# A change to a kernel

A Trainium2 kernel in raw Bass. Each change is traced through the code before it is run; then its result is given, and at the end why.

## The inputs

From the reference program:

~~~python
D_MODEL = 2048
BATCH = 1
SEQ = 256
DEPTH = 1
MEM_LEN = 256
MLA_HEADS = 8
MLA_NOPE_DIM = 128
MLA_ROPE_DIM = 64
MLA_QK_DIM = MLA_NOPE_DIM + MLA_ROPE_DIM
MLA_V_DIM = 128
MLA_Q_RANK = 512
MLA_KV_RANK = 256
SB_HEADS = 8
SB_HEAD_DIM = 128
MLA_OUT = MLA_HEADS * MLA_V_DIM
SB_OUT = SB_HEADS * SB_HEAD_DIM
D_MIX = MLA_OUT + SB_OUT
IN_SPLITS = (MLA_Q_RANK,
             MLA_Q_RANK + MLA_KV_RANK,
             MLA_Q_RANK + MLA_KV_RANK + MLA_ROPE_DIM,
             MLA_Q_RANK + MLA_KV_RANK + MLA_ROPE_DIM + SB_OUT,
             MLA_Q_RANK + MLA_KV_RANK + MLA_ROPE_DIM + 2 * SB_OUT)
IN_COLS = MLA_Q_RANK + MLA_KV_RANK + MLA_ROPE_DIM + 3 * SB_OUT
MEM_HEADS = 4
MEM_HEAD_DIM = 128
N_GROUPS = 4
EXPERTS_PER_GROUP = 8
N_EXPERTS = N_GROUPS * EXPERTS_PER_GROUP
TOP_K = 2
D_EXPERT = 512
Q_BLOCK = 128
ROPE_THETA = 10000.0
EPS = 1e-6
kernel_name = "hymba_mla_stickbreaking_hiermoe_block"
~~~

The reference program's inputs, by name, type and shape:

~~~text
x: float32 [1, 256, 2048]
mem: float32 [1, 256, 2048]
positions: int32 [1, 256]
norm_mix: float32 [1, 2048]
w_in: float32 [1, 2048, 3904]
norm_q_lat: float32 [1, 512]
w_q_b: float32 [1, 512, 1536]
norm_kv_lat: float32 [1, 256]
w_kv_b: float32 [1, 256, 2048]
norm_mla_out: float32 [1, 1024]
norm_sb_out: float32 [1, 1024]
w_out: float32 [1, 2048, 2048]
norm_mem_x: float32 [1, 2048]
norm_mem_src: float32 [1, 2048]
w_mem_q: float32 [1, 2048, 512]
w_mem_kv: float32 [1, 2048, 1024]
w_mem_o: float32 [1, 512, 2048]
norm_ffn: float32 [1, 2048]
w_group: float32 [1, 2048, 4]
b_group: float32 [1, 4]
w_expert_router: float32 [1, 2048, 32]
b_expert: float32 [1, 32]
w_gate: float32 [1, 32, 2048, 512]
w_up: float32 [1, 32, 2048, 512]
w_down: float32 [1, 32, 512, 2048]
norm_final: float32 [2048]
~~~

## The kernel

This version passes the check below. Parts that the changes do not touch are left out, as marked.

~~~python
from contextlib import ExitStack
import concourse.bass as bass
from concourse import mybir
F32 = mybir.dt.float32
F32R = mybir.dt.float32r
I32 = mybir.dt.int32
U32 = mybir.dt.uint32
ALU = mybir.AluOpType
ACT = mybir.ActivationFunctionType
AX = mybir.AxisListType.X
P = 128
SEQ, D = 256, 2048
TT = SEQ // P
KD = D // P
Q_RANK, KV_RANK, ROPE = 512, 256, 64
HEADS, HD = 8, 128
MEM_HEADS = 4
GROUPS, PER_GROUP = 4, 8
EXPERTS = GROUPS * PER_GROUP
FE = 512
# ... lines 21 to 26 stand in the diff
SC_MLA = float(HD + ROPE) ** -0.5
SC_SB = float(HD) ** -0.5
BLK = 3 * P
RING = 4
BY_GAIN = 3
X_PARTS = 4
# ... lines 33 to 35 left out
UK = 2
UN = 512
Q_LAT, KV_LAT, SB_Q, SB_K, SB_V, Q_PE, Q_NOPE, K_NOPE, V_MLA = 0, 1, 2, 4, 6, 8, 9, 11, 13
MEM_K, MEM_V, W_OUT, MEM_Q, MEM_O, CHUNKS = 15, 16, 17, 25, 26, 30
def chunk_tiles(c):
    if Q_PE <= c < K_NOPE:
        return Q_RANK // P
    if K_NOPE <= c < MEM_K:
        return KV_RANK // P
    if W_OUT <= c < MEM_Q:
        return HEADS
    return MEM_HEADS if c >= MEM_O else KD
def chunk_cols(c):
    return KV_RANK + ROPE if c == KV_LAT else UN
UNITS = []
# ... lines 51 to 55 left out
POS = {unit: n for n, unit in enumerate(UNITS)}
START = [POS[(c, 0)] for c in range(CHUNKS)]
DONE = [POS[(c, chunk_tiles(c) // UK - 1)] + 1 for c in range(CHUNKS)]
LATENT = [(c, i) for c in range(Q_PE, MEM_K) for i in range(chunk_tiles(c) // UK)]
MEM_UNITS = [(c, i) for c in (MEM_K, MEM_V) for i in range(KD // UK)]
OUT_PAIRS = [0, 1, 4, 2, 5, 6, 3, 7]
# ... lines 62 to 68 stand in the diff
    SPLIT0[_name] = _n
    _n += _k
SPLIT_K = dict(SPLITS)
SPLIT_BANK = []
# ... lines 73 to 78 left out
def layer(nc, x, mem, positions, norm_mix, w_in, norm_q_lat, w_q_b, norm_kv_lat, w_kv_b,
# ... lines 80 to 84 left out
    def S(name):
        if name not in sems:
            sems[name] = ctx.enter_context(nc.semaphore(name))
        return sems[name]
    with ctx:
        base = nc.sbuf_base + (-nc.sbuf_base) % 64
        at = [base]
        limit = nc.sbuf_usable_end
        def place(name, shape, dt=F32, offset=None):
            size = 4
            for s in shape[1:]:
                size *= s
            if offset is None:
                offset = at[0]
                at[0] += size + (-size) % 64
            assert offset + size <= limit, (name, offset + size, limit)
            return nc.alloc_sbuf_tensor_at(name, shape, dt, offset=offset)
        x_res = place("x_res", [P, TT, D])
        a_hi_at = at[0]
        a_hi = place("a_hi", [P, KD, SEQ], F32R)
# ... lines 105 to 108 left out
        w_hi = place("w_hi", [P, RING, UK, UN], F32R)
        w_lo = place("w_lo", [P, RING, UK, UN], F32R)
        nat = place("nat", [P, 2, TT, UN])
        km_at = at[0]
        km_t = place("km_t", [P, MEM_HEADS, SEQ])
        v_mem = place("v_mem", [P, TT, UN])
        ident = place("ident", [P, P])
# ... lines 116 to 121 stand in the diff
        before = sb_mask[:, 0:P]
        g_nat_at = at[0]
        g_nat = place("g_nat", [86, P])
        g_t = place("g_t", [P, 86])
        g_ffn = place("g_ffn", [P, KD])
        sums = place("sums", [P, 16])
# ... lines 128 to 133 stand in the diff
        rel = place("rel", [P, 2, TT])
        chunk_ss = place("chunk_ss", [P, TT, 4])
# ... lines 136 to 159 left out
        gu = [place("gu0", [P, 2, 2, KD // 2, FE], offset=e_at),
              place("gu1", [P, 2, 2, KD // 2, FE], offset=w_at)]
        down0 = place("down0", [P, 2, D], offset=e_at + 4 * 16 * 1024)
        down1 = place("down1", [P, 2, D], offset=a_lo_at)
        a2_hi = place("a2_hi", [P, KD, SEQ], F32R, offset=e_at)
        a2_lo = place("a2_lo", [P, KD, SEQ], F32R, offset=e_at + 16 * 1024)
# ... lines 166 to 171 left out
        sb_m = place("sb_m", [P, BLK])
        row_m = place("row_m", [P, HEADS, TT])
# ... lines 174 to 181 stand in the diff
        h_t = place("h_t", [P, 2, 4, SEQ], offset=a_hi_at + 4096)
        junk1 = place("junk1", [P, UN], offset=e_at + 40 * 1024)
        junk2 = place("junk2", [P, UN], offset=a_hi_at + 12 * 1024)
        end_at = e_at + 80 * 1024
        w_r = place("w_r", [P, KD, 36], offset=end_at)
        b_r = place("b_r", [P, 36], offset=end_at + 2304)
        rt = place("rt", [P, 800], offset=end_at + 2496)
# ... lines 189 to 194 stand in the diff
        hot_f = place("hot_f", [P, 2, TT, SLOTS], offset=above_at)
        turned_6 = place("turned_6", [P, TT + 1, P], offset=mla_mask_at)
        comb = place("comb", [P, TT, NJ, SLOTS], offset=end_at + 6144)
# ... lines 198 to 204 left out
        h_nat = place("h_nat", [P, TT, KD, P], offset=a_hi_at)
        ps = [ctx.enter_context(nc.psum_tensor(f"ps{i}", [P, 512], F32)) for i in range(8)]
# ... lines 207 to 233 left out
        def chunk_out(c):
            if c in BY_VECTOR:
                return S("chunk_added"), BY_VECTOR.index(c) + 1
            return S("chunk_copied"), sum(1 for d in range(c + 1) if d not in BY_VECTOR)
# ... lines 238 to 251 left out
        qm_t = qsb_t
        bank0 = {}
# ... lines 254 to 263 left out
        def acc_bank(c):
            if c in (MEM_K, MEM_V):
                return 2
            return 2 * ((c - W_OUT) % 2) if c >= W_OUT else 2 * (c % 2)
        def bank_user(c):
            return {MEM_K: V_MLA, MEM_V: MEM_K, W_OUT: V_MLA + 1, W_OUT + 1: MEM_V}.get(c, c - 2)
        SS_MEM, SS_X, SS_Q, SS_KV, SS_A, SS_B, SS_X1, SS_X2, = range(0, 16, 2)
        block = ctx.enter_context(nc.Block())
        @block.sync
        def _(sp):
            def load_small():
# ... lines 275 to 282 left out
                sp.dma_start(g_ffn[:, :], norm_ffn[0].rearrange("(p k) -> p k", k=KD)).then_inc(
                    S("ffn_gain_loaded"), 16)
            for u, (c, i) in enumerate(UNITS):
# ... lines 286 to 291 left out
                if u >= RING:
                    sp.wait_ge(S("w_split"), u - RING + 1)
                dst = w_raw[:, u % RING, :, 0:chunk_cols(c)]
                (src,) = unit_src(c, i)
                if len(src.shape) == 4:
                    for k in range(UK):
                        sp.dma_start(dst[:, k, :].rearrange("p (h c) -> p h c", h=src.shape[2]),
# ... lines 299 to 312 stand in the diff
            def load_down(e, used=None):
                wd = w_down[0, e].rearrange("(j p) d -> p j d", p=P)
                for b, dst in enumerate((down0, down1)):
                    if used is not None:
                        sp.wait_ge(S(f"down_used{b}"), used)
                    for jj in range(2):
# ... lines 319 to 333 stand in the diff
            load_down(AHEAD, AHEAD)
            with sp.Fori(0, (EXPERTS - AHEAD - 1) // 2) as i:
# ... lines 336 to 339 left out
            sp.wait_ge(S("routed"), 1)
# ... lines 341 to 363 left out
        def _(pe):
# ... lines 365 to 389 left out
            def project_units(c, units, a0=0, hi=a_hi, lo=a_lo):
                kn, n = chunk_tiles(c), chunk_cols(c)
                acc = [ps[acc_bank(c) + t] for t in range(TT)]
                for i in units:
                    if i == 0 and c >= 2:
                        pe.wait_ge(*chunk_out(bank_user(c)))
                    u = POS[(c, i)]
                    pe.wait_ge(S("w_rounded"), u + 1)
                    pe.wait_ge(S("w_split"), u + 1)
                    for j in range(UK):
                        k = i * UK + j
                        for t in range(TT):
                            xh = hi[:, a0 + k, t * P:(t + 1) * P]
                            xl = lo[:, a0 + k, t * P:(t + 1) * P]
                            wh, wl = w_hi[:, u % RING, j, 0:n], w_lo[:, u % RING, j, 0:n]
                            pe.matmul(acc[t][:, 0:n], xh, wh, start=(k == 0), stop=False)
# ... lines 406 to 411 stand in the diff
                j = TURNED.index(c)
                if c in (KV_LAT, Q_PE):
                    pe.wait_ge(S("roped"), 1 if c == KV_LAT else 2)
                else:
                    pe.wait_ge(*chunk_out(c))
                for b in range(1 if c == KV_LAT else 2):
                    m = bank0[c] + b
                    bank = ps[turn_bank(m)]
                    if m >= 4:
                        pe.wait_ge(S("turn_copied"), turn_free(m))
# ... lines 422 to 564 left out
            for q in range(1, D // UN):
                project(W_OUT + 2 * q)
                pe.wait_ge(*chunk_out(W_OUT + 2 * q - 1))
                pe.wait_ge(S("turn_copied"), bank0[MEM_K] + 2)
                split_turn("memx", x_res, 4 * (q - 1), 4 * q)
                project(W_OUT + 2 * q + 1, a0=HEADS)
            pe.wait_ge(S("split_lo"), SPLIT0["memx"] + KD - 4)
# ... lines 572 to 615 stand in the diff
                    if q >= 1:
                        pe.wait_ge(S("h_copied"), 4 * q - 2 + 2 * b)
                    for i in range(2):
                        for t in range(TT):
                            k = 4 * q + 2 * b + i
                            mm = pe.transpose(ps[4 + b][:, i * SEQ + t * P:i * SEQ + (t + 1) * P],
                                              x_res[:, t, k * P:(k + 1) * P], ident[:, :])
                    mm.then_inc(S("h_turned"), 1)
            def router_logits(q):
                pe.wait_ge(S("h_copied"), 4 * q + 4)
                for i in range(4):
                    k = 4 * q + i
                    for t in range(TT):
                        mm = pe.matmul(ps[6 + t][:, 0:36], h_t[:, q % 2, i, t * P:(t + 1) * P],
# ... lines 630 to 645 stand in the diff
            pe.matmul(ps[2][:, 0:TT * EXPERTS], before, sel, start=True, stop=False)
            pe.matmul(ps[2][:, EXPERTS:TT * EXPERTS], ones[:, :], sel[:, 0:EXPERTS], start=False,
                      stop=True).then_inc(S("ranked"), 1)
            pe.matmul(ps[3][:, 0:EXPERTS], ones[:, :], sel[:, 0:EXPERTS], start=True, stop=False)
# ... lines 650 to 676 stand in the diff
                        mm = pe.matmul(
                            ps[5][j * SLOTS:(j + 1) * SLOTS, 0:2 * P].rearrange(
# ... lines 679 to 684 stand in the diff
                return pe.matmul(ps[g][:, :], turned_6[rows, t, :], y_sb[rows, :], start=True, stop=True)
            def expert(n, side, loads, m=None):
                for b in range(2):
                    if m is not None:
# ... lines 689 to 692 left out
                        for g in range(NJ):
                            mm = combine(b, g)
                        mm.then_inc(S("combined"), 1)
                    if b == 0:
# ... lines 697 to 703 stand in the diff
                pe.wait_ge(S("act_ready"), n + 1)
                if m is not None:
                    pe.wait_ge(S("bank6_copied"), n)
                for t in range(TT):
                    mm = pe.transpose(ps[6][:, t * P:(t + 1) * P],
                                      comb[:, t].rearrange("p g s -> p (g s)"), ident[:, :])
                pe.transpose(ps[6][:, TT * P:(TT + 1) * P], act[:, :], ident[:, :]).then_inc(
# ... lines 711 to 728 left out
            def last_expert(n, loads, m):
# ... lines 730 to 749 left out
                pe.transpose(ps[6][:, TT * P:(TT + 1) * P], act[:, :], ident[:, :]).then_inc(
# ... lines 751 to 756 left out
                for g in range(NJ):
                    rows = slice(g * SLOTS, (g + 1) * SLOTS)
                    pe.matmul(ps[g][:, :], turned_6[rows, 0, :], y_sb[rows, :], start=False,
                              stop=True).then_inc(S("last_combined"), 1)
                for g in range(NJ):
                    rows = slice(g * SLOTS, (g + 1) * SLOTS)
# ... lines 763 to 769 stand in the diff
            expert(0, 0, 1)
# ... lines 771 to 775 left out
        def _(sc):
# ... lines 777 to 797 left out
            def split_head(name, g0, used=0, a0=0, hi=a_hi, k_from=0, k_to=None):
                k0, kn = SPLIT0[name], SPLIT_K[name]
                if used:
                    sc.wait_ge(S("w_used"), used)
                for k in range(k_from, kn if k_to is None else k_to):
                    b = (k0 + k) // 2
                    sc.wait_ge(S("split_turned"), b + 1)
                    i = k % 2
                    sc.activation(hi[:, a0 + k, :], ps[SPLIT_BANK[b]][:, i * SEQ:(i + 1) * SEQ], ACT.Copy,
                                  scale=1.0 if g0 is None else g_t[:, g0 + k:g0 + k + 1]
                                  ).then_inc(S("split_hi"), 1)
# ... lines 809 to 822 left out
            def to_nat(c, col):
                j = TURNED.index(c)
                if j >= 2:
                    sc.wait_ge(S("turned"), bank0[TURNED[j - 1]])
                chunk_copy(c, lambda t: nat[:, j % 2, t, :], col)
            def x_squares(q, chunk_junk):
                for t in range(TT):
                    if xsq[0]:
                        sc.wait_ge(S("x_squared"), xsq[0])
                    sc.activation(chunk_junk[:, :], x_res[:, t, q * UN:(q + 1) * UN], ACT.Square,
                                  accum_out=chunk_ss[:, t, q:q + 1]).then_inc(S("x_squared"), 1)
                    xsq[0] += 1
# ... lines 835 to 959 left out
            for c in range(W_OUT, MEM_Q):
                rounded(DONE[c] + RING)
                if c > W_OUT and (c - W_OUT) % 2 == 0:
# ... lines 963 to 998 stand in the diff
            sc.wait_ge(S("logits"), 2)
            for i in (2, 3):
                sc.activation(h_t[:, 1, i, :], ps[5][:, i % 2 * SEQ:(i % 2 + 1) * SEQ], ACT.Copy,
                              scale=g_t[:, 82 + i:83 + i]).then_inc(S("h_copied"), 1)
            sc.wait_ge(S("rstd"), 7)
            sc.wait_ge(S("w_used"), len(UNITS))
            sc.wait_ge(S("logits"), 4)
            for t in range(TT):
                sc.activation(h_nat[:, t], x_res[:, t, :].rearrange("q (p k) -> q k p", k=KD), ACT.Copy,
                              scale=rstd[:, SS_X2 + t:SS_X2 + t + 1]).then_inc(S(f"h_ready{t}"), 1)
            sc.wait_ge(S("logits_ready"), 1)
            sc.activation(rt[:, 664:672], rt[:, 656:664], ACT.Exp).then_inc(S("group_exp"), 1)
            sc.wait_ge(S("second_gap"), 1)
            sc.activation(rt[:, 674:676], rt[:, 672:674], ACT.Exp).then_inc(S("second_exp"), 1)
            def slots_copy(n, first=False):
# ... lines 1014 to 1020 stand in the diff
                    sc.wait_ge(S("act_ready"), n)
# ... lines 1022 to 1027 left out
                sc.activation(turned_6[:, :, :], ps[6][:, 0:(TT + 1) * P].rearrange(
                    "p (t a) -> p t a", t=TT + 1), ACT.Copy).then_inc(S("bank6_copied"), 1)
                sc.wait_ge(S("down_used1"), n + 1)
                sc.activation(y_sb[:, :], ps[7][:, :], ACT.Copy).then_inc(S("y_copied"), 1)
# ... lines 1032 to 1068 left out
        def _(ve):
            done = [0]
            steps = [0]
            def link(ins):
                steps[0] += 1
                ins.then_inc(S("vector_step"), 1)
                ve.wait_ge(S("vector_step"), steps[0])
            def split_w(upto):
                for u in range(done[0], min(upto, len(UNITS))):
                    n = chunk_cols(UNITS[u][0])
                    ve.wait_ge(S("w_rounded"), u + 1)
                    ve.tensor_tensor(w_lo[:, u % RING, :, 0:n], w_raw[:, u % RING, :, 0:n],
                                     w_hi[:, u % RING, :, 0:n], ALU.subtract).then_inc(
                                         S("w_split"), 1)
                done[0] = max(done[0], upto)
            def split_rest(name, g0, a0=0, hi=a_hi, lo=a_lo, k_from=0, k_to=None):
                k0, kn = SPLIT0[name], SPLIT_K[name]
                for k in range(k_from, kn if k_to is None else k_to):
                    b, i = (k0 + k) // 2, k % 2
                    ve.wait_ge(S("split_hi"), k0 + k - i + 2)
                    ve.scalar_tensor_tensor(
                        out=lo[:, a0 + k, :], in0=ps[SPLIT_BANK[b]][:, i * SEQ:(i + 1) * SEQ],
                        scalar=1.0 if g0 is None else g_t[:, g0 + k:g0 + k + 1],
                        in1=hi[:, a0 + k, :], op0=ALU.mult, op1=ALU.subtract).then_inc(
                            S("split_lo"), 1)
# ... lines 1094 to 1102 left out
            def copy_turned(c):
                dst = None if c == KV_LAT else turned_dst(c)
                for b in range(1 if c == KV_LAT else 2):
                    m = bank0[c] + b
                    ve.wait_ge(S("turned"), m + 1)
                    if c == KV_LAT:
                        ve.tensor_copy(kpe_t[:, :], ps[turn_bank(m)][:, 0:SEQ]).then_inc(
                            S("turn_copied"), 1)
                    else:
                        ve.tensor_copy(dst[:, 2 * b:2 * b + 2, :].rearrange("p h t -> p (h t)"),
                                       ps[turn_bank(m)][:, :]).then_inc(S("turn_copied"), 1)
# ... lines 1114 to 1262 left out
            def add_heads(c):
# ... lines 1264 to 1277 left out
                    ve.sem_inc(S("chunk_added"), 1)
                else:
                    ins.then_inc(S("chunk_added"), 1)
            def x_sums(col, squares_):
                ve.wait_ge(S("x_squared"), squares_)
                ve.tensor_reduce(sums[:, col:col + TT].rearrange("p (t a) -> p t a", a=1),
                                 chunk_ss[:, :, :], AX, ALU.add).then_inc(S("sums_made"), 1)
            def memx_rests(q):
                split_rest("memx", 32, hi=a2_hi, lo=a2_lo, k_from=4 * q, k_to=4 * q + 4)
            ve.wait_ge(S("rstd"), 5)
            for c in range(W_OUT, MEM_Q):
                split_w(DONE[c] + RING - (1 if c == W_OUT else 0))
                add_heads(c)
                if c == W_OUT + 1:
                    copy_turned(MEM_K)
                if c > W_OUT and (c - W_OUT) % 2 == 0:
# ... lines 1294 to 1319 stand in the diff
                    if q >= 2:
                        ve.wait_ge(S("logits"), q - 1)
                    ve.tensor_scalar(h_t[:, q % 2, i, :],
# ... lines 1323 to 1333 stand in the diff
                n = 1
                for d in dims:
                    n *= d
                v = rt[:, a:a + n]
                names = "abcd"[:len(dims)]
                if len(dims) > 1:
                    v = v.rearrange(f"p ({' '.join(names)}) -> p {' '.join(names)}",
                                    **{m: d for m, d in zip(names, dims)})
                return v
            def bc(v, *shape):
                return v.to_broadcast([P, *shape])
# ... lines 1345 to 1350 left out
            picks = field(400, 2, TT, EXPERTS)
            sel = field(528, TT, EXPERTS)
            base_row = field(592, TT, EXPERTS)
# ... lines 1354 to 1360 stand in the diff
            ve.wait_ge(S("logits"), 4)
            ve.wait_ge(S("router_consts"), 3)
# ... lines 1363 to 1372 left out
            ve.tensor_tensor(gx, gl, bc(gm8[:, :, 0:1], TT, GROUPS), ALU.subtract).then_inc(
# ... lines 1374 to 1390 left out
            ve.tensor_tensor(sel, picks[:, 0], picks[:, 1], ALU.add).then_inc(S("chosen"), 1)
            ve.tensor_tensor(gap.rearrange("p (t a) -> p t a", a=1), em8[:, :, 1:2], em8[:, :, 0:1],
                             ALU.subtract).then_inc(S("second_gap"), 1)
            def gates():
                ve.wait_ge(S("group_exp"), 1)
                ve.wait_ge(S("second_exp"), 1)
                link(ve.tensor_reduce(gsum, gexp, AX, ALU.add))
                link(ve.tensor_scalar(den, r2, 1.0, None, ALU.add))
# ... lines 1399 to 1408 stand in the diff
                                         in1=base_row, op0=ALU.mult, op1=ALU.add))
            flat = row.rearrange("p t e -> p (t e)").rearrange("p (a n) -> p a n", a=1)
# ... lines 1411 to 1415 left out
            def pick_hot(n):
                it = iota32[:, :].rearrange("p (a s) -> p a s", a=1)
                rb = rel[:, :, :].rearrange("p i t -> p (i t)").rearrange("p (i a) -> p i a", a=1)
                ve.tensor_tensor(hot_f[:, :, :, :].rearrange("p i t s -> p (i t) s"),
                                 bc(it, 2 * TT, SLOTS), bc(rb, 2 * TT, SLOTS),
                                 ALU.is_equal).then_inc(S("pick_hot"), 1)
                ve.wait_ge(S("pick_hot"), n + 1)
                ve.tensor_tensor(hot[:, :, :], hot_f[:, 0], hot_f[:, 1], ALU.add).then_inc(
# ... lines 1424 to 1537 left out
            def link(ins):
                steps[0] += 1
                ins.then_inc(S("gp_step"), 1)
                gp.wait_ge(S("gp_step"), steps[0])
# ... lines 1542 to 1641 left out
~~~

## The check

Each version is built for the chip and then run in the instruction-level simulator with its race detector on. The run must end, and the outputs must be finite and agree with the reference within bounds. A version can fail by a data race, a semaphore race, a deadlock, NaN or inf, wrong values, a read of memory that it has not written, or a refusal by the build. The simulator fills memory that was never written with NaN and refuses most reads of bytes that still belong to an earlier tile.

## Change 1, to the kernel above

~~~diff
--- before.py
+++ after.py
@@ -21,6 +21,7 @@
 SLOTS = 32
 NJ = P // SLOTS
 MAX_PASSES = SEQ // SLOTS
+FIRST_PIECES = [(0, 2), (2, 4), (4, 8)]
 AHEAD = 3
 PASS_ROWS = EXPERTS * SLOTS
 EPS = 1e-6
@@ -62,7 +63,7 @@
 TURNED = [SB_Q, SB_Q + 1, SB_K, SB_K + 1, KV_LAT, Q_PE, Q_NOPE, Q_NOPE + 1, K_NOPE, K_NOPE + 1,
           MEM_K, MEM_Q]
 BY_VECTOR = list(range(W_OUT, MEM_Q)) + list(range(MEM_O, CHUNKS))
-SPLITS = [("mix", KD), ("q", 4), ("kv", 2), ("mem", KD), ("out", KD), ("memx", KD), ("memo", MEM_HEADS)]
+SPLITS = [("mix", KD), ("q", 4), ("kv", 2), ("mem", KD), ("out", KD), ("memx", KD)]
 SPLIT0 = {}
 _n = 0
 for _name, _k in SPLITS:
@@ -116,6 +117,7 @@
         ones = place("ones", [P, P])
         above_at = at[0]
         above = place("above", [P, P])
+        sb_mask_at = at[0]
         sb_mask = place("sb_mask", [P, BLK])
         mla_mask_at = at[0]
         mla_mask = place("mla_mask", [P, BLK])
@@ -128,6 +130,7 @@
         rstd = place("rstd", [P, 16])
         rope_cs = place("rope_cs", [P, 2, TT, ROPE // 2])
         small = place("small", [P, 64])
+        hot_0 = place("hot_0", [P, TT, SLOTS])
         minus_half = place("minus_half", [P, TT])
         iota32 = place("iota32", [P, SLOTS])
         gate_w = place("gate_w", [P, 2, TT])
@@ -174,8 +177,8 @@
         row_n = place("row_n", [P, HEADS, TT])
         row_s = place("row_s", [P, HEADS, TT])
         row_r = place("row_r", [P, HEADS, TT])
-        pm = place("pm", [P, 2, TT, SEQ], offset=a_hi_at)
-        pmt = place("pmt", [P, 2, TT, SEQ], offset=a_hi_at + 4096)
+        pm = place("pm", [P, 2, 2, SEQ], offset=a_hi_at + 12 * 1024)
+        pmt = place("pmt", [P, 2, 2, 2, P], offset=a_hi_at + 4096)
         mrow = place("mrow", [P, 4, MEM_HEADS, TT], offset=a_hi_at + 8192)
         o_mem = place("o_mem", [P, TT, UN], offset=w_at + 48 * 1024)
         memo_lo = place("memo_lo", [P, MEM_HEADS, SEQ], F32R, offset=w_at + 52 * 1024)
@@ -189,6 +192,7 @@
         top_i = place("top_i", [P, 2, TT, 8], U32, offset=end_at + 5696)
         xe = place("xe", [P, KD, SLOTS], offset=end_at)
         x_slots = place("x_slots", [P, UN], offset=end_at + 2048)
+        x_slots_0 = place("x_slots_0", [P, UN], offset=sb_mask_at)
         y_sb = place("y_sb", [P, UN], offset=end_at + 4096)
         comb_0 = place("comb_0", [P, TT, SLOTS], offset=g_nat_at)
         hot = place("hot", [P, TT, SLOTS], offset=g_nat_at + 256)
@@ -299,14 +303,15 @@
                                      src[:, k]).then_inc(S(f"w_loaded{u % RING}"), 16)
                 else:
                     sp.dma_start(dst, src).then_inc(S(f"w_loaded{u % RING}"), 16)
-            def load_gate_up(e, side, used=None, halves=(0, 1)):
+            def load_gate_up(e, side, used=None, halves=(0, 1), sides=(0, 1)):
                 wg = w_gate[0, e].rearrange("(p k) f -> p (k f)", k=KD)
                 wu = w_up[0, e].rearrange("(p k) f -> p (k f)", k=KD)
                 half = KD // 2 * FE
                 for b in halves:
                     if used is not None:
                         sp.wait_ge(S(f"gu_used{b}"), used)
-                    for m, w in enumerate((wg, wu)):
+                    for m in sides:
+                        w = (wg, wu)[m]
                         sp.dma_start(gu[side][:, b, m].rearrange("p k f -> p (k f)"),
                                      w[:, b * half:(b + 1) * half]).then_inc(
                                          S(f"gu_loaded{side}{b}"), 16)
@@ -319,15 +324,25 @@
                         sp.dma_start(dst[:, jj, :], wd[:, 2 * b + jj, :]).then_inc(
                             S(f"down_loaded{2 * b + jj}"), 16)
             sp.wait_ge(S("w_used"), START[MEM_O])
-            sp.wait_ge(S("mem_scores"), MEM_HEADS)
+            sp.wait_ge(S("mem_scored"), 4)
             load_gate_up(0, 0)
             load_down(0)
+            sp.wait_ge(S("w_split"), len(UNITS))
+            load_gate_up(1, 1, halves=(0,), sides=(0,))
             sp.wait_ge(S("w_used"), len(UNITS))
-            sp.wait_ge(S("w_split"), len(UNITS))
-            load_gate_up(1, 1)
-            for e in range(2, AHEAD):
-                load_gate_up(e, e % 2, e - 1)
-                load_down(e - 1, e - 1)
+            load_gate_up(1, 1, halves=(0,), sides=(1,))
+            load_gate_up(1, 1, halves=(1,))
+            for n, (k0, k1) in enumerate(FIRST_PIECES):
+                if k1 < KD // 2:
+                    sp.wait_ge(S("first_used"), n + 1)
+                else:
+                    sp.wait_ge(S("gu_used0"), 1)
+                for m, w in enumerate((w_gate, w_up)):
+                    sp.dma_start(gu[0][:, 0, m, k0:k1, :].rearrange("p k f -> p (k f)"),
+                                 w[0, 2].rearrange("(p k) f -> p (k f)", k=KD)[:, k0 * FE:k1 * FE]
+                                 ).then_inc(S("gu_loaded00"), 16)
+            load_gate_up(2, 0, 1, halves=(1,))
+            load_down(1, 1)
             load_gate_up(AHEAD, AHEAD % 2, AHEAD - 1, halves=(0,))
             load_down(AHEAD - 1, AHEAD - 1)
             load_gate_up(AHEAD, AHEAD % 2, AHEAD - 1, halves=(1,))
@@ -406,6 +421,9 @@
                             pe.matmul(acc[t][:, 0:n], xh, wl, start=False, stop=False)
                             mm = pe.matmul(acc[t][:, 0:n], xl, wh, start=False, stop=(k == kn - 1))
                     mm.then_inc(S("w_used"), 1)
+            def keep_running(bank, n):
+                for _ in range(n):
+                    pe.matmul(ps[bank][:, 0:P], ident[:, :], ident[:, :], start=True, stop=True)
             def project(c, a0=0, hi=a_hi, lo=a_lo):
                 project_units(c, range(chunk_tiles(c) // UK), a0, hi, lo)
             def turn(c):
@@ -572,44 +590,94 @@
             project_units(MEM_Q, range(0, 3), 0, a2_hi, a2_lo)
             pe.wait_ge(*chunk_out(MEM_Q - 1))
             split_turn("memx", x_res, KD - 4, KD)
-            project_units(MEM_Q, range(3, 6), 0, a2_hi, a2_lo)
-            pe.wait_ge(S("split_lo"), SPLIT0["memx"] + KD)
-            project_units(MEM_Q, range(6, 8), 0, a2_hi, a2_lo)
-            turn(MEM_Q)
-            pe.wait_ge(S("turn_copied"), bank0[MEM_Q] + 2)
-            def mem_scores(h):
-                for t in range(TT):
-                    mm = pe.matmul(ps[h][:, t * SEQ:(t + 1) * SEQ], qm_t[:, h, t * P:(t + 1) * P],
-                                   km_t[:, h, :], start=True, stop=True)
-                mm.then_inc(S("mem_scores"), 1)
-            def mem_turn(h):
-                pe.wait_ge(S("mem_probs"), h + 1)
-                if h >= 2:
-                    pe.wait_ge(S("mem_pt"), h - 1)
-                for m in range(2):
-                    for t in range(TT):
-                        mm = pe.transpose(ps[4 + 3 * (h % 2)][:, m * SEQ + t * P:m * SEQ + (t + 1) * P],
-                                          pm[:, h % 2, t, m * P:(m + 1) * P], ident[:, :])
+            project_units(MEM_Q, [3], 0, a2_hi, a2_lo)
+            def project_tile(c, i, t, hi, lo):
+                kn = chunk_tiles(c)
+                u = POS[(c, i)]
+                acc = ps[acc_bank(c) + t]
+                pe.wait_ge(S("w_rounded"), u + 1)
+                pe.wait_ge(S("w_split"), u + 1)
+                for j in range(UK):
+                    k = i * UK + j
+                    xh, xl = hi[:, k, t * P:(t + 1) * P], lo[:, k, t * P:(t + 1) * P]
+                    wh, wl = w_hi[:, u % RING, j, :], w_lo[:, u % RING, j, :]
+                    pe.matmul(acc[:, :], xh, wh, start=(k == 0), stop=False)
+                    pe.matmul(acc[:, :], xh, wl, start=False, stop=False)
+                    mm = pe.matmul(acc[:, :], xl, wh, start=False, stop=(k == kn - 1))
+                if t == TT - 1:
+                    mm.then_inc(S("w_used"), 1)
+                return mm
+            def turn_queries(t):
+                pe.wait_ge(S(f"queries_copied{t}"), 1)
+                for f in range(MEM_HEADS):
+                    mm = pe.transpose(ps[5 + t][:, f * P:(f + 1) * P],
+                                      nat[:, 1, t, f * P:(f + 1) * P], ident[:, :])
+                mm.then_inc(S("turned"), 1)
+            def mem_scores(t):
+                pe.wait_ge(S("turn_copied"), bank0[MEM_Q] + t + 1)
+                for p in range(2):
+                    for i in range(2):
+                        h = 2 * p + i
+                        mm = pe.matmul(ps[2 - 2 * t + p][:, i * SEQ:(i + 1) * SEQ],
+                                       qm_t[:, h, t * P:(t + 1) * P], km_t[:, h, :], start=True, stop=True)
+                    mm.then_inc(S("mem_scored"), 1)
+            def mem_turn(t, p):
+                n = 2 * t + p
+                pe.wait_ge(S("mem_probs"), n + 1)
+                if n >= 2:
+                    pe.wait_ge(S("mem_pt"), n - 1)
+                for i in range(2):
+                    for m in range(2):
+                        mm = pe.transpose(ps[4 + 3 * p][:, (2 * i + m) * P:(2 * i + m + 1) * P],
+                                          pm[:, p, i, m * P:(m + 1) * P], ident[:, :])
                 mm.then_inc(S("mem_pturned"), 1)
-            def mem_values(h):
-                pe.wait_ge(S("mem_pt"), h + 1)
-                for t in range(TT):
+            def mem_values(t, p):
+                pe.wait_ge(S("mem_pt"), 2 * t + p + 1)
+                for i in range(2):
+                    h = 2 * p + i
                     for m in range(2):
-                        mm = pe.matmul(ps[5 + t][:, h * HD:(h + 1) * HD],
-                                       pmt[:, h % 2, m, t * P:(t + 1) * P],
+                        mm = pe.matmul(ps[5 + t][:, h * HD:(h + 1) * HD], pmt[:, p, i, m, :],
                                        v_mem[:, m, h * HD:(h + 1) * HD], start=(m == 0), stop=(m == 1))
                 mm.then_inc(S("mem_o"), 1)
+            def memo_turn(t):
+                pe.wait_ge(S("mem_o_copied"), 2 * t + 2)
+                for h in range(MEM_HEADS):
+                    mm = pe.transpose(ps[5 + t][:, h * P:(h + 1) * P],
+                                      o_mem[:, t, h * HD:(h + 1) * HD], ident[:, :])
+                mm.then_inc(S("memo_turned"), 1)
+            for i in (4, 5):
+                project_tile(MEM_Q, i, 0, a2_hi, a2_lo)
+            pe.wait_ge(S("split_lo"), SPLIT0["memx"] + KD)
+            project_tile(MEM_Q, 6, 0, a2_hi, a2_lo)
+            project_tile(MEM_Q, 7, 0, a2_hi, a2_lo).then_inc(S("queries_made"), 1)
+            project_tile(MEM_Q, 4, 1, a2_hi, a2_lo)
+            turn_queries(0)
+            project_tile(MEM_Q, 5, 1, a2_hi, a2_lo)
+            mem_scores(0)
+            project_tile(MEM_Q, 6, 1, a2_hi, a2_lo)
+            project_tile(MEM_Q, 7, 1, a2_hi, a2_lo)
+            mem_turn(0, 0)
+            mem_turn(0, 1)
+            turn_queries(1)
+            mem_values(0, 0)
+            mem_scores(1)
+            mem_values(0, 1)
+            memo_turn(0)
+            mem_turn(1, 0)
+            mem_turn(1, 1)
+            mem_values(1, 0)
+            mem_values(1, 1)
             pe.wait_ge(*chunk_out(MEM_Q - 1))
-            for h in range(MEM_HEADS):
-                mem_scores(h)
-            for i in range(MEM_HEADS + 1):
-                if i < MEM_HEADS:
-                    mem_turn(i)
-                if i >= 1:
-                    mem_values(i - 1)
-            pe.wait_ge(S("mem_o_copied"), TT)
-            split_turn("memo", o_mem)
-            pe.wait_ge(S("split_lo"), SPLIT0["memo"] + MEM_HEADS)
+            pe.wait_ge(S("memo_lo"), 1)
+            project_tile(MEM_O, 0, 0, a_hi, memo_lo)
+            memo_turn(1)
+            project_tile(MEM_O, 1, 0, a_hi, memo_lo).then_inc(S("tile_made"), 1)
+            project_tile(MEM_O + 1, 0, 0, a_hi, memo_lo)
+            project_tile(MEM_O + 1, 1, 0, a_hi, memo_lo).then_inc(S("tile_made"), 1)
+            pe.wait_ge(S("memo_lo"), 2)
+            for q in range(2):
+                for i in range(2):
+                    project_tile(MEM_O + q, i, 1, a_hi, memo_lo)
             def router_turn(q):
                 pe.wait_ge(*chunk_out(MEM_O + q))
                 for b in range(2):
@@ -630,16 +698,16 @@
                                        w_r[:, k, :], start=(k == 0), stop=(k == KD - 1))
                 mm.then_inc(S("logits"), 1)
             pe.wait_ge(S("router_loaded"), 4 * 16)
-            for q in range(4):
+            router_turn(0)
+            for q in (2, 3):
                 project_units(MEM_O + q, [0], lo=memo_lo)
-                if q >= 1:
-                    router_turn(q - 1)
+                router_turn(q - 1)
                 project_units(MEM_O + q, [1], lo=memo_lo)
-                if q >= 2:
-                    router_logits(q - 2)
+                router_logits(q - 2)
             router_turn(3)
             router_logits(2)
             router_logits(3)
+            keep_running(1, 12)
             pe.wait_ge(S("chosen"), 1)
             sel = rt[:, 528:528 + TT * EXPERTS]
             pe.wait_ge(*chunk_out(CHUNKS - 1))
@@ -650,27 +718,33 @@
             pe.matmul(ps[3][:, 0:EXPERTS], ones[:, :], sel[:, EXPERTS:TT * EXPERTS], start=False,
                       stop=True).then_inc(S("counted"), 1)
             def gather(n, first=False):
-                pe.wait_ge(S("hot_ready"), n + 1)
                 if first:
                     pe.wait_ge(S("h_copied"), 16)
                 else:
+                    pe.wait_ge(S("hot_ready"), n + 1)
                     pe.wait_ge(S("xe_ready"), n)
                 for t in range(TT):
                     if first:
-                        pe.wait_ge(S(f"h_ready{t}"), 1)
+                        pe.wait_ge(S("hot_0_ready"), t + 1)
                     for g in range(NJ):
-                        mm = pe.matmul(ps[4][g * SLOTS:(g + 1) * SLOTS, :], hot[:, t, :],
-                                       h_nat[:, t, 4 * g:4 * g + 4, :].rearrange("p k d -> p (k d)"),
+                        if first:
+                            h, rows = hot_0[:, t, :], x_res[:, t, :].rearrange(
+                                "q (p k) -> q k p", k=KD)[:, 4 * g:4 * g + 4, :]
+                        else:
+                            h, rows = hot[:, t, :], h_nat[:, t, 4 * g:4 * g + 4, :].rearrange(
+                                "p k d -> p (k d)")
+                        mm = pe.matmul(ps[4][g * SLOTS:(g + 1) * SLOTS, :], h, rows,
                                        start=(t == 0), stop=(t == TT - 1))
                 mm.then_inc(S("gathered"), 1)
-            def gather_turn(n):
+            def gather_turn(n, slots=x_slots):
                 pe.wait_ge(S("slots_copied"), n + 1)
                 for j in range(NJ):
-                    mm = pe.transpose(ps[4][:, j * P:(j + 1) * P], x_slots[:, j * P:(j + 1) * P],
+                    mm = pe.transpose(ps[4][:, j * P:(j + 1) * P], slots[:, j * P:(j + 1) * P],
                                       ident[:, :])
                 mm.then_inc(S("slots_turned"), 1)
-            def gate_up(b, side, loads):
-                pe.wait_ge(S(f"gu_loaded{side}{b}"), 32 * loads)
+            def gate_up(b, side, loads, first=False):
+                more = 32 * (len(FIRST_PIECES) - 1) if side == 0 and b == 0 and not first else 0
+                pe.wait_ge(S(f"gu_loaded{side}{b}"), 32 * loads + more)
                 for kk in range(KD // 2):
                     k = b * (KD // 2) + kk
                     for j in range(NJ):
@@ -679,6 +753,8 @@
                                 "s (m f) -> s m f", m=2),
                             xe[:, k, :], gu[side][:, b, :, kk, j * P:(j + 1) * P],
                             start=(k == 0), stop=(k == KD - 1))
+                    if first and k + 1 in (FIRST_PIECES[0][1], FIRST_PIECES[1][1]):
+                        mm.then_inc(S("first_used"), 1)
                 mm.then_inc(S(f"gu_used{b}"), 1)
             def combine(t, g):
                 rows = slice(g * SLOTS, (g + 1) * SLOTS)
@@ -697,7 +773,10 @@
                         pe.wait_ge(S("xe_ready"), n + 1)
                         if m is not None:
                             pe.wait_ge(S("act_ready"), n)
-                    gate_up(b, side, loads)
+                    gate_up(b, side, loads, first=m is None)
+                if m is None:
+                    for t in range(TT):
+                        pe.wait_ge(S(f"h_ready{t}"), 1)
                 gather(n + 1)
                 gather_turn(n + 1)
                 pe.wait_ge(S("comb_ready"), TT * (n + 1))
@@ -763,7 +842,9 @@
                     pe.matmul(ps[NJ + g][:, :], turned_6[rows, 1, :], y_sb[rows, :], start=True,
                               stop=True).then_inc(S("last_combined"), 1)
             gather(0, first=True)
-            gather_turn(0)
+            keep_running(1, 3)
+            gather_turn(0, x_slots_0)
+            keep_running(1, 4)
             pe.wait_ge(S("routed"), 1)
             pairs = pe.value_load(n_iter[0:1, 2:3], min_val=EXPERTS // 2 - 1,
                                   max_val=MAX_PASSES * EXPERTS // 2 - 1)
@@ -963,36 +1044,51 @@
                     memx_heads((c - W_OUT) // 2 - 1)
             rounded(START[MEM_Q] + 3 + RING)
             memx_heads(3)
-            rounded(DONE[MEM_Q] + RING - 1)
+            rounded(DONE[MEM_Q])
             sc.wait_ge(S("rstd"), 6)
-            to_nat(MEM_Q, SS_X1)
-            rounded(DONE[MEM_Q] + RING)
-            sc.wait_ge(S("w_used"), START[MEM_O])
-            for i in range(MEM_HEADS + 1):
-                if i < MEM_HEADS:
-                    h = i
-                    sc.wait_ge(S("mem_max"), h + 1)
-                    if h >= 2:
-                        sc.wait_ge(S("mem_pturned"), h - 1)
-                    for t in range(TT):
-                        ins = sc.activation(pm[:, h % 2, t, :], ps[h][:, t * SEQ:(t + 1) * SEQ],
-                                            ACT.Exp, bias=mrow[:, 1, h, t:t + 1], scale=SC_SB,
-                                            accum_out=mrow[:, 2, h, t:t + 1])
-                    ins.then_inc(S("mem_probs"), 1)
-                if i >= 1:
-                    h = i - 1
-                    sc.wait_ge(S("mem_pturned"), h + 1)
-                    if h >= 2:
-                        sc.wait_ge(S("mem_o"), h - 1)
-                    sc.activation(pmt[:, h % 2].rearrange("p m t -> p (m t)"),
-                                  ps[4 + 3 * (h % 2)][:, :],
-                                  ACT.Copy).then_inc(S("mem_pt"), 1)
-            split_head("memo", None, START[MEM_O])
-            for q in range(4):
-                if q >= 1:
-                    sc.wait_ge(*chunk_out(MEM_O + q - 1))
-                    x_squares(q - 1, junk2)
-                rounded(DONE[MEM_O + q] + RING)
+            sc.wait_ge(S("queries_made"), 1)
+            sc.activation(nat[:, 1, 0, :], ps[acc_bank(MEM_Q)][:, :], ACT.Copy,
+                          scale=rstd[:, SS_X1:SS_X1 + 1]).then_inc(S("queries_copied0"), 1)
+            def mem_exp(t, p):
+                n = 2 * t + p
+                sc.wait_ge(S("mem_max"), n + 1)
+                if n >= 2:
+                    sc.wait_ge(S("mem_pturned"), n - 1)
+                for i in range(2):
+                    h = 2 * p + i
+                    ins = sc.activation(pm[:, p, i, :], ps[2 - 2 * t + p][:, i * SEQ:(i + 1) * SEQ],
+                                        ACT.Exp, bias=mrow[:, 1, h, t:t + 1], scale=SC_SB,
+                                        accum_out=mrow[:, 2, h, t:t + 1])
+                ins.then_inc(S("mem_probs"), 1)
+            def mem_pt(t, p):
+                n = 2 * t + p
+                sc.wait_ge(S("mem_pturned"), n + 1)
+                if n >= 2:
+                    sc.wait_ge(S("mem_o"), n - 1)
+                sc.activation(pmt[:, p].rearrange("q i m t -> q (i m t)"), ps[4 + 3 * p][:, :],
+                              ACT.Copy).then_inc(S("mem_pt"), 1)
+            def memo_high(t):
+                sc.wait_ge(S("memo_turned"), t + 1)
+                sc.activation(a_hi[:, 0:MEM_HEADS, t * P:(t + 1) * P],
+                              ps[5 + t][:, :].rearrange("p (h t) -> p h t", h=MEM_HEADS),
+                              ACT.Copy).then_inc(S("memo_hi"), 1)
+            rounded(POS[(MEM_O, 0)] + 1)
+            mem_exp(0, 0)
+            mem_exp(0, 1)
+            mem_pt(0, 0)
+            mem_pt(0, 1)
+            rounded(POS[(MEM_O, 0)] + 3)
+            mem_exp(1, 0)
+            mem_exp(1, 1)
+            memo_high(0)
+            mem_pt(1, 0)
+            mem_pt(1, 1)
+            rounded(POS[(MEM_O, 0)] + 4)
+            memo_high(1)
+            for q in range(1, 4):
+                rounded(DONE[MEM_O + q - 1] + RING)
+                sc.wait_ge(*chunk_out(MEM_O + q - 1))
+                x_squares(q - 1, junk2)
             sc.wait_ge(*chunk_out(CHUNKS - 1))
             x_squares(3, junk2)
             sc.wait_ge(S("h_turned"), 8)
@@ -1014,7 +1110,8 @@
                 sc.wait_ge(S("gathered"), n + 1)
                 if not first:
                     sc.wait_ge(S("slots_turned"), n)
-                sc.activation(x_slots[:, :], ps[4][:, :], ACT.Copy).then_inc(S("slots_copied"), 1)
+                dst = x_slots_0 if first else x_slots
+                sc.activation(dst[:, :], ps[4][:, :], ACT.Copy).then_inc(S("slots_copied"), 1)
             def expert(n, m=None):
                 sc.wait_ge(S("gu_used1"), n + 1)
                 if m is not None:
@@ -1294,26 +1391,69 @@
                     memx_rests((c - W_OUT) // 2 - 1)
             split_w(START[MEM_Q] + 3 + RING)
             memx_rests(3)
-            split_w(DONE[MEM_Q] + RING - 2)
             x_sums(SS_X1, 4 * TT)
-            split_w(DONE[MEM_Q] + RING - 1)
-            copy_turned(MEM_Q)
-            split_w(DONE[MEM_Q] + RING)
-            for i in range(MEM_HEADS):
-                ve.wait_ge(S("mem_scores"), i + 1)
-                link(ve.tensor_reduce(mrow[:, 0, i, :], ps[i][:, :].rearrange(
-                    "p (t m) -> p t m", t=TT), AX, ALU.max))
-                ve.tensor_scalar(mrow[:, 1, i, :], mrow[:, 0, i, :], -SC_SB, None, ALU.mult).then_inc(
-                    S("mem_max"), 1)
-            ve.wait_ge(S("mem_probs"), MEM_HEADS)
-            link(ve.reciprocal(mrow[:, 3], mrow[:, 2]))
-            ve.wait_ge(S("mem_o"), MEM_HEADS)
-            for t in range(TT):
-                ve.tensor_tensor(o_mem[:, t, :].rearrange("p (h d) -> p h d", h=MEM_HEADS),
-                                 ps[5 + t][:, :].rearrange("p (h d) -> p h d", h=MEM_HEADS),
-                                 mrow[:, 3, :, t:t + 1].to_broadcast([P, MEM_HEADS, HD]),
+            split_w(DONE[MEM_Q])
+            def queries_turned(t):
+                m = bank0[MEM_Q] + t
+                ve.wait_ge(S("turned"), m + 1)
+                ve.tensor_copy(qm_t[:, 0:MEM_HEADS, t * P:(t + 1) * P],
+                               ps[5 + t][:, :].rearrange("p (h t) -> p h t", h=MEM_HEADS)).then_inc(
+                                   S("turn_copied"), 1)
+            def mem_max(t, p):
+                ve.wait_ge(S("mem_scored"), 2 * t + p + 1)
+                heads = slice(2 * p, 2 * p + 2)
+                link(ve.tensor_reduce(mrow[:, 0, heads, t:t + 1],
+                                      ps[2 - 2 * t + p][:, :].rearrange("p (i m) -> p i m", i=2), AX, ALU.max))
+                ve.tensor_scalar(mrow[:, 1, heads, t], mrow[:, 0, heads, t], -SC_SB, None,
+                                 ALU.mult).then_inc(S("mem_max"), 1)
+            def mem_norm(t, p):
+                ve.wait_ge(S("mem_probs"), 2 * t + p + 1)
+                heads = slice(2 * p, 2 * p + 2)
+                link(ve.reciprocal(mrow[:, 3, heads, t], mrow[:, 2, heads, t]))
+                ve.wait_ge(S("mem_o"), 2 * t + p + 1)
+                cols = slice(2 * p * HD, (2 * p + 2) * HD)
+                ve.tensor_tensor(o_mem[:, t, cols].rearrange("p (h d) -> p h d", h=2),
+                                 ps[5 + t][:, cols].rearrange("p (h d) -> p h d", h=2),
+                                 mrow[:, 3, heads, t:t + 1].to_broadcast([P, 2, HD]),
                                  ALU.mult).then_inc(S("mem_o_copied"), 1)
-            split_rest("memo", None, lo=memo_lo)
+            def memo_low(t):
+                ve.wait_ge(S("memo_hi"), t + 1)
+                cols = slice(t * P, (t + 1) * P)
+                ve.scalar_tensor_tensor(out=memo_lo[:, :, cols],
+                                        in0=ps[5 + t][:, :].rearrange("p (h t) -> p h t", h=MEM_HEADS),
+                                        scalar=1.0, in1=a_hi[:, 0:MEM_HEADS, cols], op0=ALU.mult,
+                                        op1=ALU.subtract).then_inc(S("memo_lo"), 1)
+            queries_turned(0)
+            mem_max(0, 0)
+            mem_max(0, 1)
+            split_w(POS[(MEM_O, 0)] + 1)
+            ve.wait_ge(S("w_used"), START[MEM_O])
+            ve.tensor_scalar(nat[:, 1, 1, :], ps[acc_bank(MEM_Q) + 1][:, :],
+                             rstd[:, SS_X1 + 1:SS_X1 + 2], None, ALU.mult).then_inc(
+                                 S("queries_copied1"), 1)
+            queries_turned(1)
+            mem_norm(0, 0)
+            mem_max(1, 0)
+            mem_max(1, 1)
+            mem_norm(0, 1)
+            split_w(POS[(MEM_O, 0)] + 2)
+            memo_low(0)
+            split_w(POS[(MEM_O, 0)] + 3)
+            mem_norm(1, 0)
+            mem_norm(1, 1)
+            split_w(POS[(MEM_O, 0)] + 4)
+            memo_low(1)
+            def add_tile(c, t):
+                xs = x_res[:, t, (c - MEM_O) * UN:(c - MEM_O + 1) * UN]
+                return ve.tensor_tensor(xs, ps[acc_bank(c) + t][:, :], xs, ALU.add)
+            for q in range(2):
+                ve.wait_ge(S("tile_made"), q + 1)
+                add_tile(MEM_O + q, 0)
+            for q in range(2):
+                split_w(DONE[MEM_O + q] + RING - 1)
+                ve.wait_ge(S("w_used"), DONE[MEM_O + q])
+                add_tile(MEM_O + q, 1).then_inc(S("chunk_added"), 1)
+                split_w(DONE[MEM_O + q] + RING)
             def router_copy(q):
                 for i in range(2 if q == 3 else 4):
                     ve.wait_ge(S("h_turned"), 2 * q + i // 2 + 1)
@@ -1323,11 +1463,10 @@
                                      ps[4 + i // 2][:, i % 2 * SEQ:(i % 2 + 1) * SEQ],
                                      g_t[:, 70 + 4 * q + i:71 + 4 * q + i], None,
                                      ALU.mult).then_inc(S("h_copied"), 1)
-            for q in range(4):
-                if q >= 1:
-                    router_copy(q - 1)
+            router_copy(0)
+            for q in (2, 3):
+                router_copy(q - 1)
                 add_chunk(MEM_O + q, q * UN)
-                split_w(DONE[MEM_O + q] + RING)
             router_copy(3)
             x_sums(SS_X2, 8 * TT)
             def field(a, *dims):
@@ -1354,7 +1493,7 @@
             gx, gexp = field(656, TT, GROUPS), field(664, TT, GROUPS)
             gap, r2 = field(672, TT), field(674, TT)
             gsum, den = field(676, TT, 1), field(678, TT)
-            cnt = field(704, 8)
+            cnt, sel_rstd = field(704, 8), field(684, TT)
             group_of, row0 = field(712, EXPERTS), field(744, EXPERTS)
             gi, ei = top_i[:, 0], top_i[:, 1]
             ve.wait_ge(S("rstd"), 7)
@@ -1399,10 +1538,17 @@
                 link(ve.tensor_tensor(den, den, gsum.rearrange("p t a -> p (t a)"), ALU.mult))
                 link(ve.reciprocal(gate_w[:, 0, :], den))
                 link(ve.tensor_tensor(gate_w[:, 1, :], gate_w[:, 0, :], r2, ALU.mult))
+            ve.wait_ge(S("chosen"), 1)
+            link(ve.tensor_tensor(sel_rstd, sel[:, :, 0:1].rearrange("p t a -> p (t a)"),
+                                  rstd[:, SS_X2:SS_X2 + TT], ALU.mult))
             ve.wait_ge(S("ranked"), 1)
             rank = ps[2][:, 0:TT * EXPERTS].rearrange("p (t e) -> p t e", t=TT)
             r0 = row0.rearrange("p (a e) -> p a e", a=1)
-            ve.tensor_tensor(base_row, rank, bc(r0, TT, EXPERTS), ALU.add)
+            link(ve.tensor_tensor(base_row, rank, bc(r0, TT, EXPERTS), ALU.add))
+            for t in range(TT):
+                ve.tensor_scalar(hot_0[:, t, :], iota32[:, :], base_row[:, t, 0:1],
+                                 sel_rstd[:, t:t + 1], ALU.is_equal, ALU.mult).then_inc(
+                                     S("hot_0_ready"), 1)
             link(ve.tensor_scalar(row, rank, -(SLOTS - 1) / 2.0, 1.0 / SLOTS, ALU.add, ALU.mult))
             link(ve.tensor_scalar(row, row, magic, -magic, ALU.add, ALU.add))
             link(ve.scalar_tensor_tensor(out=row, in0=row, scalar=float(SLOTS * EXPERTS - SLOTS),
~~~

### Trace

**Step 1. Hunks.**
1. `FIRST_PIECES` is new.
2. `SPLITS` loses "memo".
3. `sb_mask_at`, `hot_0` are new; `x_slots_0` [P,512] is placed on `sb_mask_at`.
4. `pm` moves to `a_hi_at`+12 KiB; `pmt` is reshaped.
5. SP: `load_gate_up` gains `sides`; waits on `mem_scored`, `w_split`, `w_used`, `first_used`, `gu_used0`; expert 2 half 0 comes in three pieces.
6. PE: `keep_running` on `ps[1]`; memory attention per token tile on `ps[0..7]`; MEM_O, MEM_O+1 per tile; router loop; first gather from `hot_0`, `x_res`; `gate_up` counts.
7. ACT: `mem_exp`, `mem_pt`, `memo_high`, moved `rounded` calls.
8. DVE: `queries_turned`, `mem_max`, `mem_norm`, `memo_low`, `add_tile`, `sel_rstd`, `hot_0`.

**Step 2. Units and banks.** MEM_Q=25 has 8 units; call `START[MEM_O]` S, so MEM_Q unit i is S-8+i (the `UNITS` lines are left out; this follows from the constants in use). `acc_bank`: 25→0, 26→2, 27→0. Scores use `ps[2-2t+p]`: t=0 banks 2,3; t=1 banks 0,1. Turned probabilities use banks 4 and 7; queries, values and memo use `ps[5+t]`.

**Step 3. Deadlock in the weight ring?** `w_used` rises only on t=1, so it stays at S-4 while tile 0 runs units S-4..S-1. `rounded(DONE[MEM_Q])` covers up to unit S-1, whose slot was last used by S-5, needing `w_used`≥S-4. That is met by `project_units(MEM_Q,[3])`. The body of `rounded` is left out. Unit S needs `w_used`≥S-3, given by `project_tile(MEM_Q,4,1)`, which precedes `mem_scores(0)`. `rounded(S+4)` needs S, given before `mem_turn(0,0)`. `rounded(S+6)` needs S+2, which needs `memo_lo`≥2; `memo_high(1)` precedes it on ACT and `memo_low(1)` precedes the adds on DVE. No cycle appears.

**Step 4. `ps[5]` in tile 0.** Accessors: `mem_values(0,p)` writes columns 256p..256p+255; `mem_norm(0,p)` reads the same columns.

PE order: `mem_values(0,0)` (`mem_o`=1), `mem_scores(1)`, `mem_values(0,1)` (`mem_o`=2), `memo_turn(0)`.
DVE order: `queries_turned(1)`, `mem_norm(0,0)`, `mem_max(1,0)`, `mem_max(1,1)`, `mem_norm(0,1)`.

Does PE's write in `mem_values(0,1)` follow DVE's read in `mem_norm(0,0)`? The waits in front of it are `pe.wait_ge(S("mem_pt"), 2)` and, in `mem_scores(1)`, `pe.wait_ge(S("turn_copied"), bank0[MEM_Q] + 2)`. The second is raised by `queries_turned(1)`, the DVE step before `mem_norm(0,0)`. The first comes from ACT's `mem_pt(0,1)`, whose chain holds no `mem_o_copied` wait. Does the read follow the write instead? It waits for `mem_o`≥1 only. So once `queries_turned(1)` completes, DVE does a reciprocal and reads `ps[5][:, 0:256]`, while PE issues four score matmuls and then writes `ps[5][:, 256:512]`. Both cover 128 partitions of one 512-column bank. The Trainium skill, page "PSUM — Partial Sum Buffer", states that two engines on the same bank and quadrant at once collide even at disjoint columns, and that guarding must be by bank. Nothing orders this pair. The removed code waited `mem_o`≥MEM_HEADS before any read, and that wait went with it.

**Step 5. `ps[6]` in tile 1.** PE runs `mem_values(1,0)` (`mem_o`=3) and directly `mem_values(1,1)`, waiting only `mem_pt`≥4. DVE `mem_norm(1,0)` waits `mem_probs`≥3 and `mem_o`≥3, then reads `ps[6][:, 0:256]`. The write to columns 256..511 has no wait on `mem_o_copied`≥3. This is a second unordered pair in one bank.

**Step 6. Other handovers on banks 5, 6.** `mem_values(0,0)` overwrites the turned queries: `mem_scores(0)` waited `turn_copied`≥bank0+1 earlier on PE. `mem_values(1,0)` is behind the bank0+2 wait. `memo_turn(t)` waits `mem_o_copied`≥2t+2. `memo_low` waits `memo_hi`, so ACT's and DVE's reads are apart. The lines that last read banks 4 to 7 for the "memx" split are covered by `split_lo`≥SPLIT0+16 before `turn_queries(0)`.

**Step 7. Score banks.** `mem_exp` waits `mem_max`, which follows the linked reduce. `mem_scores(1)` writes `ps[0]`: ACT's copy raised `queries_copied0`, awaited in `turn_queries(0)`. It writes `ps[1]`: `turn_queries(1)` waited `queries_copied1`. MEM_O tile 0 writes `ps[2]` after `mem_probs`≥4 was seen in `mem_turn(1,1)`, which also frees banks 0, 1, 3. `add_tile(MEM_O,0)` reads `ps[2]` behind `tile_made`≥1 while PE is on banks 0, 3 or 1. These close.

**Step 8. `pm`, `pmt`, `a_hi`.** `a_hi` k-tiles 0..3 are bytes 0..4095; `pmt` 4096..8191; `mrow` 8192..8319; `pm` 12288..16383. `memo_high(0)` therefore no longer lands on probabilities. `junk2` shares 12288..14335 with `pm`; `x_squares` follows `memo_high(1)`, which waited `memo_turned`≥2, raised by a PE instruction after all `mem_turn` transposes. `pm` reuse waits `mem_pturned`≥n-1; `pmt` reuse waits `mem_o`≥n-1. For n=2 both are 1, the matching p=0 use.

**Step 9. `chunk_added`.** Only `add_tile(…,1)` increments, once per chunk, so `chunk_out` counts are unchanged. The tile 0 add is earlier on the same in-order DVE queue and carries no increment of its own.

**Step 10. Expert loads.** `gu_loaded10`: two DMAs, 32, as before. `gu_loaded00`: expert 0 gives 32; the pieces give 6×16=96, total 128. Expert 2 waits 32×2+64=128. Can the wait for 32 be met by piece increments? Pieces start behind `first_used`≥1, raised after that wait. `first_used` fires at k+1=2 and 4, only with b=0; pieces (0,2), (2,4) wait 1, 2; (4,8) waits `gu_used0`≥1. The early load of `gu[1][:,0,0]` covers `w_at`..+16 KiB behind `w_split`≥all; the placing of `w_raw` is left out.

**Step 11. First gather.** `rt` field 684..685 lies between `den` (678..679) and `cnt` (704). `sel_rstd` waits `chosen`; `base_row` is linked before `hot_0` reads it; both pointer scalars are fp32. `gather(0)` waits `hot_0_ready` per tile; `gather(1)` now follows the `h_ready` waits. `x_slots_0` is 2048 bytes from `sb_mask_at`: 1536 of `sb_mask`, then 512 of `mla_mask`, where `turned_6` starts. `before` is read by the rank matmul ahead of `gathered`. The first `turned_6` copy follows `gather_turn(0)` through PE order and its bank 6 wait. `keep_running(1,12)` writes `ps[1]`, last read by the add of chunk 29; `router_turn(3)` waited `chunk_out(29)`. `hot_0` adds 256 bytes.

**Step 12. Weighing.** Counts, ring waits and SBUF aliases close on printed lines. The open faults are the bank-level pairs of steps 4 and 5. The bytes are disjoint, so values in the simulator could still agree, but the check lists a PSUM bank conflict as a data race, and the missing order holds on every schedule. The forecast is a race report on `ps[5]` between `mem_norm(0,0)` and `mem_values(0,1)`, with the `ps[6]` pair next.

Verdict before the run: it fails with a data race (chance of passing: 17 in 100).

### Result

The version failed with a data race.

~~~text
PsumBankConflict: PSUM bank conflict (core 0): DVE READ(ps5) and the earlier PE WRITE(ps5) both use PSUM bank 5, partitions 0-31, and nothing orders them: the earlier instruction is PE instruction #1960 and engine DVE is only synchronized with PE instructions through #1952.
Prior Instruction I-3137 :  PE Matmult out=[dt.float32@ps5_set+384:[[512, 128], [1, 128]]] in=[dt.float32@v_mem_57_set+896:[[1024, 128], [1, 128]], dt.float32@pmt_114_set+896:[[1024, 128], [1, 128]]] start_tensor_calc=False stop_tensor_calc=True tile_size=(128, 128) tile_position=(0, 0)  update:S[mem_o]++1
Current Instruction I-5740 : DVE TensorTensor wait:S[mem_o]>=1 out=[dt.float32@o_mem_116_set:[[1024, 128], [1, 256]]] in=[dt.float32@ps5_set:[[512, 128], [1, 256]], dt.float32@mrow_115_set+24:[[32, 128], [2, 2], [0, 128]]] op=AluOpType.mult  update:S[mem_o_copied]++1
~~~

## Trying a fix

Step 4 found it: DVE's `mem_o`>=1 covers PE through #1952; #1960, four score and four value matmuls later, writes `ps5` from column 384. `mem_norm` must wait for its tile's last value matmul, which also closes step 5's `ps[6]` pair; PE need not stall.

~~~diff
--- before.py
+++ after.py
@@ -1411,5 +1411,5 @@
                 heads = slice(2 * p, 2 * p + 2)
                 link(ve.reciprocal(mrow[:, 3, heads, t], mrow[:, 2, heads, t]))
-                ve.wait_ge(S("mem_o"), 2 * t + p + 1)
+                ve.wait_ge(S("mem_o"), 2 * t + 2)
                 cols = slice(2 * p * HD, (2 * p + 2) * HD)
                 ve.tensor_tensor(o_mem[:, t, cols].rearrange("p (h d) -> p h d", h=2),
~~~

Each tile's reads now follow both its value groups, and `memo_turn(t)` already waits for both reads. The new risk is a cycle: `mem_values(0,1)` needs `queries_turned(1)` and `mem_pt(0,1)`, both ahead of the moved wait, and `mem_values(1,1)` needs only `mem_max(1,1)` and `memo_high(0)`, fed by earlier DVE work. No cycle appears. A fault in the later router or expert code, on left-out lines, could still show; passing is likely. Chance of passing: 84 in 100.

The patched version passed the check.

The run confirms that raising the target to `2 * t + 2` cures the fault; it was not on a chip. The bank read in `mem_norm(0, 0)` gives up its overlap with `mem_values(0, 1)`, and `mem_max(1, 0)` queues behind it. Placing `mem_norm(0, 0)` after `mem_max(1, 1)` would avoid that queueing (not run).

## Why change 1 failed

The rule, in the message and in the Trainium skill, page "PSUM — Partial Sum Buffer", is that two engines must be ordered per bank and quadrant, not per address. Before the change, `ve.wait_ge(S("mem_o"), MEM_HEADS)` kept both of the vector engine's reads of the values in `ps[5]` and `ps[6]` behind all the value matmuls.

On a chip, harm comes whenever the two accesses overlap in time: that page reports `PSUM_COLLISION`, status 1004, and mostly wrong read data (not run here).

The trace in hindsight. Step 4 decided it, and step 5 holds for `ps[6]`, a pair that the message does not show and that the patched version orders with the same line. Step 12 was false in saying that counts, ring waits and SBUF aliases close on printed lines, since several of them rest on left-out lines. It also said that the check lists a PSUM bank conflict as a data race; the printed check does not name that conflict, and only the result shows it. Left-out lines stand behind steps 2 and 3 (`UNITS`, `rounded`), step 6 (`SPLIT_BANK`), step 10 (the place of `w_raw`, `loads` of 2 for expert 2) and step 11 (the bank 6 wait before the `turned_6` copy). The patched version keeps those lines unchanged, and its pass settles them for the simulator only.

To carry over. When a change splits one read of a PSUM bank into column parts with a lower semaphore target each, check every part against the matmuls still to write other columns of that bank. One of the two must wait for the other, because accesses by two engines, reads or writes, to one bank and quadrant at once collide even in disjoint columns.
